# A change to a kernel

A Trainium2 kernel in raw Bass. Each change is traced through the code before it is run; then its result is given, and at the end why.

## The inputs

From the reference program:

~~~python
D_MODEL = 1024
BATCH = 1
SEQ = 256
DEPTH = 2
N_A_LAYERS = DEPTH // 2
N_B_LAYERS = DEPTH - N_A_LAYERS
PLE_DIM = 256
DN_ALPHA = (2.0 * DEPTH) ** 0.25
DN_BETA = (8.0 * DEPTH) ** -0.25
NORM_EPS = 1e-5
ML_HEADS = 8
ML_QK_DIM = D_MODEL // (2 * ML_HEADS)
ML_V_DIM = D_MODEL // ML_HEADS
ML_CHUNK = 64
ML_Q_END = ML_HEADS * ML_QK_DIM
ML_K_END = 2 * ML_HEADS * ML_QK_DIM
ML_V_END = ML_K_END + ML_HEADS * ML_V_DIM
ML_I_END = ML_V_END + ML_HEADS
ML_F_END = ML_I_END + ML_HEADS
ML_IN_COLS = ML_F_END + D_MODEL
MLA_HEADS = 8
MLA_NOPE_DIM = 128
MLA_ROPE_DIM = 64
MLA_V_DIM = 128
MLA_KV_RANK = 256
MLA_Q_RANK = 384
ROPE_THETA = 10000.0
ATTN_BLOCK = 128
PEER_HEADS = 8
PEER_N_KEYS = 128
PEER_N_EXPERTS = PEER_N_KEYS * PEER_N_KEYS
PEER_KEY_DIM = 256
PEER_HALF = PEER_KEY_DIM // 2
PEER_TOPK = 16
PEER_BLOCK = 128
DEPTH_2 = 1
HEAD_DIM = 64
NSA_HEADS = 8
NSA_KV_GROUPS = 2
NSA_REP = NSA_HEADS // NSA_KV_GROUPS
SB_HEADS = 8
CMP_BLOCK = 32
CMP_STRIDE = 16
def setup_inputs(seed=0):
    out = dict(first_inputs(seed))
    for name, value in second_inputs(seed + 1).items():
        if name != "x":
            out[name + "_2"] = value
    return out
def setup_inputs(seed=0):
    import zlib
    import numpy as np
    out = dict(_drawn_inputs(seed))
    spreads = {}
    factors = {'a_hn_g': 3.9,
     'kv_norm_g': 7.589,
     'b_q_norm_g': 8.0,
     'cmp_pos_k_2': 194.782,
     'cmp_pos_v_2': 24.387}
    for name, (base, spread) in spreads.items():
        noise = np.random.default_rng([zlib.crc32(name.encode()), seed]).standard_normal(out[name].shape)
        drawn = base * np.exp(spread * noise) if base else spread * noise
        out[name] = __import__('jax').numpy.asarray(drawn.astype(out[name].dtype))
    for name, factor in factors.items():
        out[name] = (out[name] * factor).astype(out[name].dtype)
    return out
~~~

## The kernel

This version passes the check below. Parts that the changes do not touch are left out, as marked.

~~~python
import math
from contextlib import ExitStack
import numpy as np
import concourse.bass as bass
from concourse import mybir
F32 = mybir.dt.float32
U32 = mybir.dt.uint32
I32 = mybir.dt.int32
ALU = mybir.AluOpType
ACT = mybir.ActivationFunctionType
AX = mybir.AxisListType.X
P = 128
D = 1024
T = 256
TB = T // P
KC = D // P
# ... lines 17 to 20 left out
H = 8
# ... lines 22 to 42 left out
FC = FF // P
SCALE = 1.0 / math.sqrt(HD)
# ... lines 45 to 50 stand in the diff
    with ExitStack() as ctx:
        program(nc, a, out, ctx, dbg or {})
def program(nc, a, out, ctx, dbg):
    def sb(name, shape, dt=F32):
        return ctx.enter_context(nc.sbuf_tensor(name, shape, dt))
    sems = {}
    def sem(name):
        if name not in sems:
            sems[name] = ctx.enter_context(nc.semaphore(name))
        return sems[name]
    ring = sb("ring", [P, NW, SLOT])
    arena = sb("arena", [P, SLOTS * 2 * D])
    qreg = sb("qreg", [P, 4096])
    sreg = sb("sreg", [P, 4096])
    xt = sb("x_tok", [P, TB, D])
    yt = sb("y_tok", [P, TB, D])
    xT = sb("xT", [P, KC, T])
    lnp = sb("lnp", [P, 2, D])
    ident = sb("ident", [P, P])
    identa = sb("identa", [P, P])
    ones = sb("ones", [P, P])
    upper = sb("upper", [P, P])
    maskT = sb("maskT", [P, 384])
    maskS = sb("maskS", [P, 384])
    keep = sb("keep", [P, 384])
    maskQ = sb("maskQ", [P, 384])
    iota16 = sb("iota16", [P, 16])
    bnst = sb("bnst", [P, 2, 6])
    mv = sb("mv", [P, 2])
    var = sb("var", [P, 16])
    sdv = sb("sdv", [P, 16])
    rstd = sb("rstd", [P, 16])
    psum = [ctx.enter_context(nc.psum_tensor(f"bank{b}", [P, 512], F32)) for b in range(8)]
    def carve(region, parts=P):
        at = [0]
        def take(*shape, p=parts):
            n = int(np.prod(shape))
            v = region[0:p, at[0]:at[0] + n]
            at[0] += n
            assert at[0] <= region.shape[1], (at, region.shape)
            if len(shape) > 1:
                names = "abcd"[:len(shape)]
                v = v.rearrange(f"p ({' '.join(names)}) -> p {' '.join(names)}",
                                **{k: s for k, s in zip(names, shape)})
            return v
        return take
    bank_full = [sem(f"bank_full{b}") for b in range(8)]
    bank_free = [sem(f"bank_free{b}") for b in range(8)]
    slot_loaded = [sem(f"slot_loaded{i}") for i in range(NW)]
    place = {}
    uses = [0] * 8
    def full(eng, name):
        b, k = place[name]
        eng.wait_ge(bank_full[b], k + 1)
        return psum[b]
    def moved(eng, name):
        b, k = place[name]
# ... lines 108 to 113 stand in the diff
        def __init__(self, eng, name):
            self.eng, self.sem, self.n = eng, sem(name), 0
# ... lines 116 to 124 left out
    A = dict(qT=c(4, T), kT=c(4, T), v=c(TB, H, 129), og=c(TB, D), h=c(TB, H, 128),
             negM=c(H, 384), Pm=c(2, 384), tm=c(2, 384), hT=c(KC, T), g=c(D))
    c = carve(sreg)
    A.update(sel=c(H, P, p=8), ig=c(T, p=8), xf=c(T, p=8), ax=c(T, p=8), ex=c(T, p=8), lf=c(T, p=8),
             B=c(T, p=8), a=c(T, p=8), M=c(T, p=8), nM=c(T, p=8), m=c(T, p=8))
    c = carve(qreg)
    A.update(acol=c(TB, H), enm=c(TB, H), den=c(2, 2), rden=c(2, 2), st=c(TB * H, 6),
             mu=c(16), t1=c(16), t2=c(16), bif=c(2, p=8))
# ... lines 133 to 146 left out
    eidx = sb("eidx", [P, TB, PAIRS], U32)
    gate = sb("gate", [P, TB, PAIRS])
    gsum = sb("gsum", [P, UH])
    grec = sb("grec", [P, UH])
    idc = sb("idc", [P, SLOTS], U32)
    gcur = sb("gcur", [P, SLOTS])
    dots = sb("dots", [P, SLOTS])
    glu = sb("glu", [P, SLOTS])
# ... lines 155 to 157 left out
    M = dict(knT=c(H, T), v=c(TB, D), qnT=c(H, T), oT=c(H, T), krm=c(4, 2, T), ckvT=c(2, T),
             cqT=c(3, T), R=c(2, 2, T), K12=c(2, T), t=c(4, T))
    c = carve(sreg)
    M.update(E=c(3, 384), PT=c(4, 384), ckv=c(KV_RANK), ckv2=c(KV_RANK))
# ... lines 162 to 167 stand in the diff
    rsum = sb("rsum", [P, 3, 2])
    rrec = sb("rrec", [P, 3, 2])
    c = carve(arena)
    N = dict(qT=c(4, T), ksT=c(2, T), kwT=c(2, T), vs=c(TB, P), vw=c(TB, P), qbT=c(4, T), kbT=c(4, T),
             vb=c(TB, 512), sgm=c(16, T), oaT=c(4, T), obT=c(4, T), g1=c(D), g2=c(D), sbk=c(4, 384),
             sbp=c(2, 384))
    sbk, sbp = N["sbk"], N["sbp"]
    c = carve(qreg)
    N.update(E=c(3, 384), PT=c(4, 384), bh=c(2, 384), dist=c(384))
# ... lines 177 to 183 stand in the diff
    kcv = c(4, T)
    c = carve(arena[:, :])
    F = dict(hid=c(FC, T))
    NX = 8
    @block.tensor
    def _(pe):
        n_open = [0]
        held = set()
        def open_(name):
            b = n_open[0] % 8
            n_open[0] += 1
            k = uses[b]
            uses[b] += 1
            place[name] = (b, k)
            if k:
                pe.wait_ge(bank_free[b], k)
            return psum[b]
        def close(ins, name):
            ins.then_inc(bank_full[place[name][0]], 1)
        def mm(o, l, r, start=True, stop=True):
            return nc.tensor.matmul(o, l, r, start=start, stop=stop)
        nw = [0]
        def take(src, kc, n, p=P):
            i = nw[0]
            nw[0] += 1
            s = i % NW
            rec = dict(kind="w", src=src, slot=s, i=i, kc=kc, n=n, p=p, done=None)
            loads.append(rec)
            pe.wait_ge(slot_loaded[s], 16 * (i // NW + 1))
            v = ring[0:p, s, 0:kc * n].rearrange("p (k n) -> p k n", k=kc)
            return v, rec
# ... lines 215 to 220 stand in the diff
            return w[:, c0:c0 + n].rearrange("(k p) n -> p k n", p=P)
        def featT(name, w, src, cols, kc, rhs=None, m=P):
            o = open_(name)
            for k in range(kc):
                l = w[:, k, cols] if isinstance(cols, slice) else cols(k)
                ins = mm(o[0:m, 0:T], l, src[:, k, :], k == 0, k == kc - 1)
            close(ins, name)
        def tok(name, src, w, tb, n, kc, wk=0, cols=slice(None)):
            o = open_(name)
            for k in range(kc):
                ins = mm(o[:, 0:n], src[:, k, tb * P:(tb + 1) * P], w[:, k, cols], k == 0, k == kc - 1)
            close(ins, name)
        def transposes(name, src, dst_chunks, tbs, ready, base):
            for tb in tbs:
                pe.wait_ge(ready, base + tb + 1)
                for g0 in range(0, dst_chunks, 4):
                    g1 = min(g0 + 4, dst_chunks)
                    nm = f"{name}_{tb}_{g0 // 4}"
                    o = open_(nm)
                    for k in range(g0, g1):
                        ins = nc.tensor.transpose(o[:, (k - g0) * P:(k - g0 + 1) * P],
                                                  src[:, tb, k * P:(k + 1) * P], ident[:, :])
                    close(ins, nm)
        def await_T(name, chunks=KC):
# ... lines 245 to 256 stand in the diff
        w, rec = take(rows(win, A_G, 2 * H), KC, 2 * H)
        featT("gi", w, xT, slice(0, H), KC, m=H)
        featT("gf", w, xT, slice(H, 2 * H), KC, m=H)
# ... lines 260 to 265 stand in the diff
        pe.wait_ge(sem("gates"), 1)
        o = open_("acol")
        for tb in range(TB):
            nc.tensor.transpose(o[:, tb * H:tb * H + H], A["a"][:, tb * P:(tb + 1) * P], ident[0:H, 0:H])
            ins = nc.tensor.transpose(o[:, 16 + tb * H:16 + tb * H + H], A["m"][:, tb * P:(tb + 1) * P],
                                      ident[0:H, 0:H])
        close(ins, "acol")
        for j in range(4):
            o = open_(f"nb{j}")
            for e in range(2):
# ... lines 276 to 285 stand in the diff
                moved(pe, f"q{h // 2}")
                moved(pe, f"k{h // 2}")
            o = open_(f"mS{h}")
            mm(o[:, 0:T], A["kT"][r, h // 2, 0:P], A["qT"][r, h // 2, :])
            close(mm(o[:, T:384], A["kT"][r, h // 2, P:T], A["qT"][r, h // 2, P:T]), f"mS{h}")
        def mO(h):
            moved(pe, f"mS{h}")
            o = open_(f"mO{h}")
            pm = A["Pm"][:, h % 2, :]
            mm(o[:, 0:129], pm[:, 0:P], A["v"][:, 0, h, :])
            mm(o[:, 129:258], pm[:, P:T], A["v"][:, 0, h, :], True, False)
            close(mm(o[:, 129:258], pm[:, T:384], A["v"][:, 1, h, :], False, True), f"mO{h}")
        mS(0)
        mS(1)
        for tb in range(TB):
# ... lines 301 to 303 left out
        for h in range(H):
# ... lines 305 to 307 left out
            if h < 4:
                half, tb = h // TB, h % TB
                if tb == 0:
                    w, rec = take(rows(win, A_O + half * 512, 512), KC, 512)
# ... lines 312 to 321 stand in the diff
            def scores(tb, j):
# ... lines 323 to 326 left out
                o = open_(nm)
                for e in range(4):
                    ch = j * 4 + e
                    ins = mm(o[:, e * P:(e + 1) * P], pq[:, ch, tb * P:(tb + 1) * P], wk[:, 0, ch * P:(ch + 1) * P])
                close(ins, nm)
            for j in range(4):
                w, rec = take(rows(a["peer_w_q"][l], j * 512, 512), KC, 512)
                for e in range(4):
                    featT(f"pq{l}_{j * 4 + e}", w, xT, slice(e * P, (e + 1) * P), KC)
                last_use(rec, f"pq{l}_{j * 4 + 3}")
                if j == 0:
                    wk, rk = take(a["keysT"][l].unsqueeze(1), 1, 2048)
# ... lines 339 to 341 left out
            last_use(rk, f"sc{l}_1_3")
            aux(lnp[:, :, :], a["lnp"][l, 1], "lnp", (sem("x_ready"), TB * xv))
            for tb in range(TB):
                r = l * TB + tb
                nm = [f"pe{l}_{tb}_{half}" for half in range(2)]
                o = [open_(x) for x in nm]
                if r == 0:
                    pe.sem_inc(sem("row_free"), SLOTS)
                def body(it, first=False):
                    for s in range(SLOTS):
                        pe.wait_ge(sem("diag"), r * PAIRS + it * SLOTS + s + 1)
                        for half in range(2):
                            ins = mm(o[half][:, :], diag[:, s, :],
# ... lines 355 to 380 left out
        wd, rec = take(rows(a["kv_w_down_r"], 0, 512), KC, 512)
        for tb in range(TB):
# ... lines 383 to 386 left out
        wq, rec = take(rows(a["b_w_dq"][0], 0, Q_RANK), KC, Q_RANK)
        for tb in range(TB):
            tok(f"cq_{tb}", xT, wq, tb, Q_RANK, KC)
        last_use(rec, "cq_1")
        for tb in range(TB):
# ... lines 392 to 398 left out
        wu, rec = take(rows(a["kv_w_up"], 0, 2048), 2, 2048)
# ... lines 400 to 402 left out
        for half in range(2):
# ... lines 404 to 412 left out
        for half in range(2):
# ... lines 414 to 424 left out
        def lS(h):
# ... lines 426 to 431 left out
            o = open_(f"lS{h}")
            for tb in range(TB):
                c0, n = tb * P, (tb + 1) * P
                ts = slice(tb * P, (tb + 1) * P)
                mm(o[:, c0:c0 + n], M["qnT"][:, h, ts], M["knT"][:, h, 0:n], True, False)
                for e in range(2):
                    ins = mm(o[:, c0:c0 + n], M["R"][:, h // 4, e, ts], M["krm"][:, h % 4, e, 0:n], False, e == 1)
            close(ins, f"lS{h}")
        def lO(h):
# ... lines 441 to 445 left out
            o = open_(f"lO{h}")
            pt = M["PT"][:, h % 4, :]
            mm(o[:, 0:T], M["v"][:, 0, h * P:(h + 1) * P], pt[:, 0:T], True, False)
            close(mm(o[:, P:T], M["v"][:, 1, h * P:(h + 1) * P], pt[:, T:384], False, True), f"lO{h}")
# ... lines 450 to 458 left out
        lO(H - 1)
# ... lines 460 to 483 stand in the diff
        w, rec = take(rows(w_in, 0, 512), KC, 512)
# ... lines 485 to 490 stand in the diff
            o = open_(f"cmp{kv}")
            for g in range(2):
                for k in range(KC):
                    ins = mm(o[0:HD, g * T:(g + 1) * T], wB[:, k, kv * P + g * HD:kv * P + (g + 1) * HD], xT[:, k, :],
                             k == 0, k == KC - 1)
            close(ins, f"cmp{kv}")
# ... lines 497 to 508 stand in the diff
        last_use(rec, "vw1")
        for kv in range(2):
            w, rec = take(a[f"cmp_w1_{'kv'[kv]}_2"][0].rearrange("(l d) m -> d l m", d=HD), 32, P, p=HD)
# ... lines 512 to 516 left out
            o = open_(nm)
            for l in range(32):
                ins = mm(o[:, 0:2 * CW], w[:, l, :], ckin[:, 2 * kv:2 * kv + 2, l, :], l == 0, l == 31)
            close(ins, nm)
            last_use(rec, nm)
        moved(pe, "ch0")
        moved(pe, "ch1")
        o = open_("kc")
        close(mm(o[:, 0:2 * CW], N["w2"][:, 0:2, :].rearrange("p a b -> p (a b)"),
                 N["hid"].rearrange("p g n -> p (g n)")), "kc")
        o = open_("vc")
        close(mm(o[:, 0:HD], N["hidv"].rearrange("p g r n -> p (g r n)"), N["w2"][:, 2, :]), "vc")
        moved(pe, "kc")
        for ch in range(4):
            moved(pe, f"nq{ch}")
        for e in range(2):
            o = open_(f"cS{e}")
            r = slice(e * 64, e * 64 + 64)
            for tb in range(TB):
                for i in range(4):
                    ins = mm(o[:, (tb * 4 + i) * CW:(tb * 4 + i + 1) * CW], N["qT"][r, i, tb * P:(tb + 1) * P],
                             N["kc"][r, i // 2, :])
# ... lines 539 to 550 stand in the diff
        for tb in range(TB):
            ins = nc.tensor.transpose(o[:, tb * P:(tb + 1) * P],
                                      N["cE"][:, tb, :, :].rearrange("p h n -> p (h n)"), ident[:, :])
        close(ins, "cT")
        for nm in ("ks0", "ks1", "kw0", "kw1", "vs0", "vs1", "vw0", "vw1", "vc", "cT"):
            moved(pe, nm)
        def nS(i):
# ... lines 558 to 560 left out
            o = open_(f"nS{i}")
            for tb in range(TB):
                ins = mm(o[:, tb * P:tb * P + (tb + 1) * P], N["qT"][r, h // 2, tb * P:(tb + 1) * P],
                         kT[r, h // 4, 0:(tb + 1) * P])
            close(ins, f"nS{i}")
        def nO(h):
            moved(pe, f"nT{2 * h}")
            moved(pe, f"nT{2 * h + 1}")
            o = open_(f"nO{h}")
            g = h // 4
            r = slice((h % 2) * 64, (h % 2) * 64 + 64)
            mm(o[r, 0:T], N["vcm"][:, h, :], N["cPT"], True, False)
            for j in range(2):
                vv = (N["vw"] if j else N["vs"])
                pt = N["PT"][:, (2 * h + j) % 4, :]
                mm(o[r, 0:T], vv[:, 0, g * HD:(g + 1) * HD], pt[:, 0:T], False, False)
                ins = mm(o[r, P:T], vv[:, 1, g * HD:(g + 1) * HD], pt[:, T:384], False, j == 1)
            close(ins, f"nO{h}")
        for ch in range(4):
            moved(pe, f"bq{ch}")
            moved(pe, f"bk{ch}")
        for tb in range(TB):
# ... lines 583 to 662 left out
        o = {x: open_(f"dn_{x[0]}_{x[1]}") for x in names}
        for j in range(0, FC, 4):
            n = min(4, FC - j)
            w, rec = take(a["w_ffn_down_2"][0][j * P:(j + n) * P, :].rearrange("(k p) n -> p k n", p=P), n, D)
            for x in names:
                for k in range(n):
                    ins = mm(o[x][:, :], F["hid"][:, j + k, x[0] * P:(x[0] + 1) * P],
                             w[:, k, x[1] * 512:x[1] * 512 + 512], j + k == 0, j + k == FC - 1)
                if j + n == FC:
                    close(ins, f"dn_{x[0]}_{x[1]}")
            if j + n < FC:
                ins.then_inc(sem("down_used"), 1)
                rec["done"] = (sem("down_used"), j // 4 + 1)
    @block.sync
    def _(sp):
# ... lines 678 to 680 left out
        for r in loads:
            if r["kind"] == "w":
                if r["i"] >= NW:
                    s, v = done_of[r["i"] - NW]
                    sp.wait_ge(s, v)
                dst = ring[0:r["p"], r["slot"], 0:r["kc"] * r["n"]].rearrange("p (k n) -> p k n", k=r["kc"])
                sp.dma_start(dst, r["src"]).then_inc(slot_loaded[r["slot"]], 16)
                done_of[r["i"]] = r["done"]
            else:
                if r["after"]:
                    sp.wait_ge(*r["after"])
                sp.dma_start(r["dst"], r["src"]).then_inc(r["sem"], 16)
        for tb in range(TB):
            sp.wait_ge(sem("out_ready"), tb + 1)
            sp.dma_start(out[tb * P:(tb + 1) * P, :], yt[:, tb, :]).then_inc(sem("out_done"), 16)
        sp.wait_ge(sem("out_done"), 16 * TB)
# ... lines 697 to 702 stand in the diff
            pool.dma_start(dst, src).then_inc(sem("small"), 16)
        for t, v in ((ident, 0.0), (ones, 1.0), (upper, 1.0), (maskT, 0.0), (maskS, 0.0), (keep, 1.0), (maskQ, 0.0)):
# ... lines 705 to 710 left out
        select(ident[:, :], [[-1, P]], 0, ALU.not_equal, 1.0, 1)
# ... lines 712 to 721 left out
        pool.tensor_scalar(identa[:, :], ident[:, :], ALPHA, None, ALU.mult).then_inc(sem("consts"), 1)
# ... lines 723 to 741 left out
        for tb in range(TB):
            gathers(0, tb)
        pool.wait_ge(sem("x_ready"), TB * 3)
        pool.dma_start(M["cg"], a["kvg"]).then_inc(sem("mla_par"), 16)
        pool.dma_start(M["qg"], a["qng"]).then_inc(sem("mla_par"), 16)
# ... lines 747 to 753 stand in the diff
                          allow_small_or_imprecise_dtypes=True))
        step.go(pool.iota(N["dist"][:, P:384], [[-1, T]], base=P, channel_multiplier=1,
                          allow_small_or_imprecise_dtypes=True))
        for tb in range(TB):
# ... lines 758 to 765 left out
        for tb in range(TB):
# ... lines 767 to 773 left out
        for tb in range(TB):
# ... lines 775 to 784 left out
    def _(act):
        step = Steps(act, "act_step")
        nsq = [0]
        def f(o, i, fn, **kw):
            return nc.scalar.activation(o, i, fn, **kw)
        def evac(name, dst, src=None, fn=ACT.Copy, **kw):
            ps = full(act, name)
            free(f(dst, ps[:, 0:T] if src is None else src(ps), fn, **kw), name)
# ... lines 793 to 796 left out
        def evac_T(name, dst, chunks=KC):
            for tb in range(TB):
                for g in range(-(-chunks // 4)):
# ... lines 800 to 805 stand in the diff
        for ch in range(4):
            evac(f"q{ch}", A["qT"][:, ch, :])
        for ch in range(4):
            evac(f"k{ch}", A["kT"][:, ch, :], scale=QK ** -0.5)
        ps = full(act, "acol")
        step.go(f(A["acol"].rearrange("p b h -> p (b h)"), ps[:, 0:16], ACT.Copy))
        free(f(A["enm"].rearrange("p b h -> p (b h)"), ps[:, 16:32], ACT.Exp, scale=-1.0), "acol")
        for half in range(2):
# ... lines 814 to 816 left out
        for h in range(H):
            act.wait_ge(sem("m_arg"), h + 1)
            f(A["tm"][:, h % 2, :], A["tm"][:, h % 2, :], ACT.Exp).then_inc(sem("m_exp"), 1)
# ... lines 820 to 822 left out
        for half in range(2):
# ... lines 824 to 827 left out
        evac_T("hT", A["hT"])
        for tb in range(TB):
            sqrt(1)
        def peer(l, xv):
# ... lines 832 to 835 left out
            def gate_exp(n):
                act.wait_ge(sem("gate_arg"), l * TB * UNITS + n + 1)
                f(tsv[:, :, :], tsv[:, :, :], ACT.Exp).then_inc(sem("gate_exp"), 1)
# ... lines 839 to 875 left out
        for tb in range(TB):
# ... lines 877 to 879 left out
        for tb in range(TB):
# ... lines 881 to 886 left out
        for half in range(2):
            for tb in range(TB):
                evac(f"kvv_{tb}_{half}", M["v"][:, tb, half * 512:half * 512 + 512], lambda ps: ps[:, :])
        for half in range(2):
            for j in range(4):
                evac(f"qn{half * 4 + j}", M["qnT"][:, half * 4 + j, :])
        def softmax_exp(i, E, ready, done, pool_of):
            act.wait_ge(sem(ready), i + 1)
            for tb in range(TB):
                c0 = tb * P
                c1 = c0 + (tb + 1) * P
                ins = f(E[:, i % 3, c0:c1], E[:, i % 3, c0:c1], ACT.Exp, bias=rmax[:, i % 3, tb:tb + 1],
                        accum_out=rsum[:, i % 3, tb:tb + 1])
                if tb == 0:
                    step.go(ins)
            ins.then_inc(sem(done), 1)
        def lT(h):
            if h >= 4:
                full(act, f"lO{h - 4}")
            evac(f"lT{h}", M["PT"][:, h % 4, :], lambda ps: ps[:, 0:384])
        for h in range(H):
# ... lines 908 to 910 left out
            if h >= 2:
                evac(f"lO{h - 2}", M["oT"][:, h - 2, :])
        lT(H - 1)
        for h in (H - 2, H - 1):
            evac(f"lO{h}", M["oT"][:, h, :])
        for tb in range(TB):
# ... lines 917 to 924 stand in the diff
            for tb in range(TB):
                for g in range(2):
                    ps = full(act, f"{name}_{tb}_{g}")
                    for e in range(4):
                        k = 4 * g + e
                        ins = f(xT[:, k, tb * P:(tb + 1) * P], ps[:, e * P:(e + 1) * P], ACT.Identity,
                                scale=N["gs"][:, j, k:k + 1], bias=N["mod"][:, 2 * j, k:k + 1])
                        if e < 3:
                            step.go(ins)
                    free(ins, f"{name}_{tb}_{g}")
# ... lines 935 to 942 left out
        for tb in range(TB):
# ... lines 944 to 946 left out
        for tb in range(TB):
            ps = full(act, f"vw{tb}")
            step.go(f(N["vw"][:, tb, :], ps[:, 0:P], ACT.Copy))
            free(f(N["ga"][:, tb, :], ps[:, P:152], ACT.Sigmoid), f"vw{tb}")
        evac("ch0", N["hid"], lambda ps: ps[:, 0:2 * CW].rearrange("p (g n) -> p g n", g=2), fn=ACT.Gelu_apprx_tanh)
        evac("ch1", N["hidv"], lambda ps: ps[:, 0:2 * CW].rearrange("p (g n) -> p g n", g=2).unsqueeze(2)
             .broadcast_to([P, 2, 4, CW]), fn=ACT.Gelu_apprx_tanh)
        evac("kc", N["kc"], lambda ps: ps[:, 0:2 * CW].rearrange("p (g n) -> p g n", g=2))
        for ch in range(4):
            evac(f"bq{ch}", N["qbT"][:, ch, :])
        for ch in range(4):
            evac(f"bk{ch}", N["kbT"][:, ch, :])
        for tb in range(TB):
            evac(f"bv{tb}", N["vb"][:, tb, :], lambda ps: ps[:, :])
        act.wait_ge(sem("c_arg"), 1)
        f(N["cE"], N["cE"], ACT.Exp).then_inc(sem("c_exp"), 1)
        evac("cT", N["cPT"])
        def nT(i):
            if i >= 4:
                full(act, f"nO{(i - 4) // 2}")
# ... lines 967 to 973 left out
        def break_logs(h):
            if h:
                act.wait_ge(sem("keep"), h)
            evac(f"bS{h}", sbk[:, 0, :], lambda ps: ps[:, 0:384], scale=SCALE)
            moved(act, f"bS{h}")
            step(f(sbk[:, 1, :], sbk[:, 0, :], ACT.Abs))
            step(f(sbk[:, 1, :], sbk[:, 1, :], ACT.Exp, scale=-1.0))
            f(sbk[:, 1, :], sbk[:, 1, :], ACT.Ln, bias=1.0).then_inc(sem("b_log"), 1)
        def break_exp(h):
            act.wait_ge(sem("b_arg"), h + 1)
            f(sbp[:, h % 2, :], sbp[:, h % 2, :], ACT.Exp).then_inc(sem("broken"), 1)
# ... lines 985 to 1016 left out
    def _(dve):
        v = nc.vector
        step = Steps(dve, "dve_step")
# ... lines 1020 to 1025 left out
        def add_eps(cols, scale, eps):
            v.tensor_scalar(var[:, 0:cols], var[:, 0:cols], scale, eps, ALU.mult, ALU.add
                            ).then_inc(sem("var_ready"), 1)
        def layer_norm(tb, src, frees=()):
            for half in range(2):
                step.go(v.bn_stats(bnst[:, half, :], src[half]))
# ... lines 1032 to 1035 left out
            for half in range(2):
                ins = v.tensor_scalar(yt[:, tb, half * 512:half * 512 + 512], src[half], mv[:, 0:1], rstd[:, 0:1],
                                      ALU.subtract, ALU.mult)
                if frees:
                    free(ins, frees[half])
# ... lines 1041 to 1048 left out
        def residual_norm(name):
            for tb in range(TB):
                for half in range(2):
                    cs = slice(half * 512, half * 512 + 512)
                    ps = full(dve, f"{name}_{tb}_{half}")
                    free(v.scalar_tensor_tensor(yt[:, tb, cs], xt[:, tb, cs], ALPHA, ps[:, :], ALU.mult, ALU.add),
# ... lines 1055 to 1060 stand in the diff
        free(v.tensor_scalar(A["ig"], ps[0:H, 0:T], A["bif"][:, 0:1], None, ALU.add), "gi")
        ps = full(dve, "gf")
        free(v.tensor_scalar(A["xf"], ps[0:H, 0:T], A["bif"][:, 1:2], None, ALU.add), "gf")
# ... lines 1064 to 1069 left out
        step(v.tensor_tensor_scan(A["m"], A["B"], A["ex"], 0.0, ALU.mult, ALU.add))
        step(v.tensor_tensor(A["a"], A["ig"], A["m"], ALU.subtract))
# ... lines 1072 to 1077 stand in the diff
            for e in range(2):
                step.go(v.tensor_tensor(A["negM"][:, 2 * j + e, 0:T], ps[:, e * T:(e + 1) * T], maskT[:, 0:T], ALU.add))
# ... lines 1080 to 1082 left out
            free(ins, nm)
# ... lines 1084 to 1091 left out
        def m_fin(h):
            ps = full(dve, f"mO{h}")
# ... lines 1094 to 1100 left out
            step.go(v.tensor_scalar(A["h"][:, 0, h, :], o2[:, 0, 0:128], r_[:, 0:1], None, ALU.mult))
            free(v.tensor_scalar(A["h"][:, 1, h, :], o2[:, 1, 0:128], r_[:, 1:2], None, ALU.mult), f"mO{h}")
# ... lines 1103 to 1110 stand in the diff
            if h >= 2:
                full(dve, f"mO{h - 2}")
            free(v.tensor_tensor(A["Pm"][:, h % 2, :], A["tm"][:, h % 2, :], ps[:, 0:384], ALU.mult), f"mS{h}")
            if h + 2 < H:
                moved(dve, f"mS{h}")
# ... lines 1116 to 1121 stand in the diff
        step.go(v.tensor_tensor(A["mu"], st[:, :, 1], st[:, :, 4], ALU.add))
        step.go(v.tensor_tensor(A["t1"], st[:, :, 1], st[:, :, 4], ALU.subtract))
# ... lines 1124 to 1132 left out
        for tb in range(TB):
# ... lines 1134 to 1137 left out
            step.wait()
            hv = A["h"][:, tb, :, :].rearrange("p h n -> p (h n)")
# ... lines 1140 to 1146 stand in the diff
                    for i in range(n):
                        step.go(v.match_replace(scores[:, i, :], vals[:, i, 0:8], scores[:, i, :], -3.0e38))
# ... lines 1149 to 1158 left out
        def choose(l, n):
# ... lines 1160 to 1163 left out
            for h in range(UH):
                step.go(v.tensor_tensor(cand[:, h, :].rearrange("p (i j) -> p i j", i=16),
                                        v1[:, 2 * h, :].unsqueeze(2).broadcast_to([P, 16, 16]),
                                        v1[:, 2 * h + 1, :].unsqueeze(1).broadcast_to([P, 16, 16]), ALU.add))
# ... lines 1168 to 1173 left out
            v.tensor_tensor(tsv[:, :, :], tsv[:, :, :], gsum[:, :].unsqueeze(2).broadcast_to([P, UH, 16]),
# ... lines 1175 to 1179 left out
            for e in range(2):
                step(v.tensor_tensor(eq, p12f[:, e, :, :].unsqueeze(3).broadcast_to([P, UH, 16, 16]),
# ... lines 1182 to 1215 left out
        def peer(l):
# ... lines 1217 to 1234 left out
            for tb in range(TB):
# ... lines 1236 to 1239 left out
                src = [full(dve, x)[:, :] for x in nm]
# ... lines 1241 to 1260 left out
        for dst, shift in ((M["w1"], 0.0), (M["w2"], 0.25)):
# ... lines 1262 to 1274 left out
        for tb in range(TB):
            moved(dve, f"ckv_{tb}")
            step.go(v.tensor_tensor_reduce(out=M["oT"][:, tb, :], in0=yt[:, tb, 0:KV_RANK], in1=yt[:, tb, 0:KV_RANK],
                                           scale=1.0, scalar=0.0, op0=ALU.mult, op1=ALU.add,
                                           accum_out=M["ssq"][:, tb:tb + 1]))
# ... lines 1280 to 1289 left out
        for tb in range(TB):
            v.scalar_tensor_tensor((M["ckv"] if tb == 0 else M["ckv2"]), yt[:, tb, 0:KV_RANK], rstd[:, tb:tb + 1], M["cg"],
                                   ALU.mult, ALU.mult).then_inc(sem("ckv_ready"), 1)
        for tb in range(TB):
# ... lines 1294 to 1308 left out
        tt = [M["oT"][:, j, :] for j in range(4)]
# ... lines 1310 to 1318 left out
        for half in range(2):
            for e in range(2):
                ps = full(dve, f"qr{half}_{e}")
                free(v.tensor_copy(M["t"][:, e, :], ps[:, 0:T]), f"qr{half}_{e}")
# ... lines 1323 to 1325 left out
        def sm_max(nm, i, E, scale, bias, ready, before):
            ps = full(dve, nm)
            if before:
                full(dve, before)
            free(v.scalar_tensor_tensor(E[:, i % 3, :], ps[:, 0:384], scale, bias, ALU.mult, ALU.add), nm)
# ... lines 1331 to 1341 left out
        for h in range(H):
            sm_max(f"lS{h}", h, M["E"], MLA_SCALE, maskQ[:, :], "l_max", f"lT{h - 3}" if h >= 3 else None)
# ... lines 1344 to 1350 stand in the diff
            for tb in range(TB):
                step.go(v.tensor_tensor_reduce(out=yt[:, tb, :], in0=xt[:, tb, :], in1=xt[:, tb, :], scale=1.0,
                                               scalar=0.0, op0=ALU.mult, op1=ALU.add, accum_out=var[:, tb:tb + 1]))
# ... lines 1354 to 1356 left out
        dve.wait_ge(sem("x_ready"), TB * 6)
# ... lines 1358 to 1380 stand in the diff
            for g in range(2):
# ... lines 1382 to 1384 left out
                for hf in range(2):
                    ins = v.tensor_tensor(ckin[:, i, hf * 16:hf * 16 + 16, 0:NCMP], base[:, :, hf:hf + NCMP],
                                          pc[:, hf * 16:hf * 16 + 16].unsqueeze(2).broadcast_to([HD, 16, NCMP]), ALU.add)
                    if (g, hf) != (1, 1):
                        step.go(ins)
            ins.then_inc(sem("ckin_ready"), 1)
        ps = full(dve, "vc")
        free(v.tensor_tensor(N["vcm"], ps[:, 0:HD].unsqueeze(1).broadcast_to([P, H, HD]),
                             N["m8"].unsqueeze(2).broadcast_to([P, H, HD]), ALU.mult), "vc")
        cE = N["cE"].rearrange("p b h n -> p (b h) n")
        cmx = N["cmx"].rearrange("p b h -> p (b h)")
        csm = N["csm"].rearrange("p b h -> p (b h)")
        crc = N["crc"].rearrange("p b h -> p (b h)")
        for e in range(2):
            ps = full(dve, f"cS{e}")
            free(v.scalar_tensor_tensor(N["cE"].rearrange("p b (i e) n -> p (b i) e n", e=2)[:, :, e, :],
# ... lines 1401 to 1405 left out
        step(v.tensor_reduce(cmx, cE, AX, ALU.max))
        v.tensor_tensor(cE, cE, cmx.unsqueeze(2).broadcast_to([P, 16, CW]), ALU.subtract).then_inc(sem("c_arg"), 1)
        dve.wait_ge(sem("c_exp"), 1)
        step(v.tensor_reduce(csm, cE, AX, ALU.add))
        step(v.reciprocal(crc, csm))
        for tb in range(TB):
            moved(dve, f"vw{tb}")
            ga = N["ga"][:, tb, :].rearrange("p (h e) -> p h e", e=3)
# ... lines 1414 to 1419 stand in the diff
        def n_item(i):
# ... lines 1421 to 1427 left out
        def break_sums(h):
            z1 = sbp[:, h % 2, :]
            ps = full(dve, f"bL{h}")
            free(v.tensor_tensor(z1, z1, ps[:, 0:384], ALU.add), f"bL{h}")
            moved(dve, f"bL{h}")
            dve.sem_inc(sem("b_arg"), 1)
        def break_keep(h):
            z, z1, lk = sbk[:, 0, :], sbp[:, h % 2, :], sbk[:, 2 + h % 2, :]
            dve.wait_ge(sem("b_log"), h + 1)
            if h >= 2:
                full(dve, f"bO{h - 2}")
# ... lines 1439 to 1474 left out
        for tb in range(TB):
# ... lines 1476 to 1486 left out
        for tb in range(TB):
# ... lines 1488 to 1538 left out
~~~

## The check

Each version is built for the chip and then run in the instruction-level simulator with its race detector on. The run must end, and the outputs must be finite and agree with the reference within bounds. A version can fail by a data race, a semaphore race, a deadlock, NaN or inf, wrong values, a read of memory that it has not written, or a refusal by the build. The simulator fills memory that was never written with NaN and refuses most reads of bytes that still belong to an earlier tile.

## Change 1, to the kernel above

~~~diff
--- before.py
+++ after.py
@@ -45,6 +45,8 @@
 SLOPES = [2.0 ** (-8.0 * (i + 1) / H) for i in range(H)]
 FAR = 1e33
 NEG = -1e30
+ADA_COLS = (0, 1, 2, 3, 6, 7, 8, 9)
+ADA_GATES = (4, 5, 10, 11)
 SLOT = 4096
 NW = 4
 def build(nc, a, out, dbg=None):
@@ -108,6 +110,7 @@
         eng.wait_ge(bank_free[b], k + 1)
     def free(ins, name):
         ins.then_inc(bank_free[place[name][0]], 1)
+    ada_order, ada_at = [], {}
     loads = []
     block = ctx.enter_context(nc.Block())
     class Steps:
@@ -162,6 +165,10 @@
     c = carve(qreg)
     M.update(cq=c(TB, Q_RANK), cg=c(KV_RANK), qg=c(Q_RANK), ang=c(T), cos=c(T), sin=c(T), w1=c(T),
              w2=c(T), w3=c(T), posf=c(T), ssq=c(4), sm=c(2, 8))
+    cT = sb("cT", [P, KC])
+    scT = sb("silu_cT", [P, KC])
+    adac = sb("ada_columns", [P, 4, KC])
+    junk = sb("junk", [P, P])
     posi = sb("posi", [P, T], I32)
     invf = sb("invf", [P, 1])
     rmax = sb("rmax", [P, 3, 2])
@@ -177,7 +184,7 @@
     c = carve(sreg)
     N.update(cb=c(TB, H, CW), cE=c(TB, H, CW), cPT=c(T), vcm=c(H, HD), cdist=c(TB, CW), hid=c(2, CW), hidv=c(2, 4, CW),
              kc=c(2, CW), ga=c(TB, 24), w2=c(3, HD), m8=c(8), rv=c(2), cmx=c(TB, H), csm=c(TB, H),
-             crc=c(TB, H), cT=c(KC), scT=c(KC), mod=c(4, KC), bada=c(4, KC), ng=c(2, KC), gs=c(2, KC),
+             crc=c(TB, H), mod=c(4, KC), bada=c(4, KC), ng=c(2, KC), gs=c(2, KC),
              posc=c(2, 32, p=64))
     c = carve(N["sgm"].rearrange("p a b -> p (a b)"), 64)
     ckin = c(4, 32, CW)
@@ -215,6 +222,19 @@
         def last_use(rec, name):
             b, k = place[name]
             rec["done"] = (bank_full[b], k + 1)
+        def ada_load(j):
+            i = nw[0]
+            nw[0] += 1
+            rec = dict(kind="w", src=rows(a["w_ada_2"][0], j * 512, 512), slot=i % NW, i=i, kc=KC, n=512, p=P, done=None)
+            loads.append(rec)
+            ada_order.append(j)
+            ada_at[j] = (i % NW, 16 * (i // NW + 1), rec)
+        def ada_sum(j):
+            slot, _, rec = ada_at[j]
+            pe.wait_ge(sem("ada_part"), ada_order.index(j) + 1)
+            o = open_(f"ada{j}")
+            close(mm(o[:, :], ones[:, :], ring[:, slot, (KC - 1) * 512:KC * 512]), f"ada{j}")
+            last_use(rec, f"ada{j}")
         def aux(dst, src, key, after=None):
             loads.append(dict(kind="aux", dst=dst, src=src, sem=sem(key), after=after))
         def rows(w, c0, n):
@@ -245,12 +265,17 @@
             for tb in range(TB):
                 for g in range(-(-chunks // 4)):
                     moved(pe, f"{name}_{tb}_{g}")
-        def out_proj(name, srcT, w_dram):
+        def out_proj(name, srcT, w_dram, ada=()):
             for half in range(2):
                 w, rec = take(rows(w_dram, half * 512, 512), KC, 512)
+                if half == 1:
+                    for j in ada:
+                        ada_load(j)
                 for tb in range(TB):
                     tok(f"{name}_{tb}_{half}", srcT, w, tb, 512, KC)
                 last_use(rec, f"{name}_{TB - 1}_{half}")
+            for j in ada:
+                ada_sum(j)
         pe.wait_ge(sem("consts"), 1)
         pe.wait_ge(sem("xT_loaded"), 16)
         win = a["a_w_in"][0]
@@ -260,6 +285,7 @@
         last_use(rec, "gf")
         for nm, c0 in (("q", 0), ("k", H * QK)):
             w, rec = take(rows(win, c0, 512), KC, 512)
+            ada_load(ADA_COLS[nm == "k"])
             for ch in range(4):
                 featT(f"{nm}{ch}", w, xT, slice(ch * P, (ch + 1) * P), KC)
             last_use(rec, f"{nm}3")
@@ -276,10 +302,13 @@
                 ins = mm(o[:, e * T:(e + 1) * T], A["sel"][:, 2 * j + e, :], A["nM"][:, :])
             close(ins, f"nb{j}")
         for half in range(2):
+            ada_sum(ADA_COLS[half])
             w, rec = take(rows(win, A_V + half * 512, 512), KC, 512)
+            ada_load(ADA_COLS[2 + half])
             for tb in range(TB):
                 tok(f"v_{tb}_{half}", xT, w, tb, 512, KC)
             last_use(rec, f"v_1_{half}")
+        ada_sum(ADA_COLS[2])
         def mS(h):
             r = slice((h % 2) * 64, (h % 2) * 64 + 64)
             if h % 2 == 0:
@@ -312,10 +341,12 @@
                 tok(f"og_{tb}_{half}", xT, w, tb, 512, KC)
                 if tb == TB - 1:
                     last_use(rec, f"og_{tb}_{half}")
+            if h == 4:
+                ada_sum(ADA_COLS[3])
         transposes("hT", A["h"].rearrange("p a b c -> p a (b c)"), KC, range(TB), sem("h_ready"), 0)
         await_T("hT")
         aux(lnp[:, :, :], a["lnp"][0, 0], "lnp")
-        out_proj("mix0", A["hT"], a["a_w_out"][0])
+        out_proj("mix0", A["hT"], a["a_w_out"][0], ADA_COLS[4:6])
         def peer(l, xv):
             transposes(f"xT{xv}", xt, KC, range(TB), sem("x_ready"), TB * (xv - 1))
             await_T(f"xT{xv}")
@@ -460,24 +491,9 @@
         for h in range(H):
             moved(pe, f"lO{h}")
         aux(lnp[:, :, :], a["lnp"][1, 0], "lnp", (sem("x_ready"), TB * 2))
-        out_proj("mix1", M["oT"], a["b_w_out"][0])
+        out_proj("mix1", M["oT"], a["b_w_out"][0], ADA_COLS[6:8])
         peer(1, 4)
         ple(1, 5)
-        pe.wait_ge(sem("silu_c"), 1)
-        for j in range(12):
-            w, rec = take(rows(a["w_ada_2"][0], j * 512, 512), KC, 512)
-            part = j // 2
-            nm = f"ada{j}"
-            o = open_(nm)
-            if part in (2, 5):
-                for k in range(KC):
-                    ins = mm(o[:, :], N["scT"][:, k:k + 1].broadcast_to([P, P]), w[:, k, :], k == 0, k == KC - 1)
-            else:
-                for e in range(4):
-                    for k in range(KC):
-                        ins = mm(o[:, e:e + 1], w[:, k, e * P:(e + 1) * P], N["scT"][:, k:k + 1], k == 0, k == KC - 1)
-            close(ins, nm)
-            last_use(rec, nm)
         transposes("xT6", yt, KC, range(TB), sem("xn_ready"), 0)
         await_T("xT6")
         w_in = a["w_in_2r"]
@@ -485,6 +501,7 @@
         for ch in range(4):
             featT(f"nq{ch}", w, xT, slice(ch * P, (ch + 1) * P), KC)
         last_use(rec, "nq3")
+        ada_load(ADA_GATES[0])
         w, rec = take(rows(w_in, 512, 512), KC, 512)
         wB = w
         for kv in range(2):
@@ -497,12 +514,15 @@
         for g in range(2):
             featT(f"ks{g}", w, xT, slice(256 + g * P, 256 + (g + 1) * P), KC)
         last_use(rec, "ks1")
+        ada_load(ADA_GATES[1])
+        ada_sum(ADA_GATES[0])
         w, rec = take(rows(w_in, 1024, 384), KC, 384)
         for g in range(2):
             featT(f"kw{g}", w, xT, slice(g * P, (g + 1) * P), KC)
         for tb in range(TB):
             tok(f"vs{tb}", xT, w, tb, P, KC, cols=slice(2 * P, 3 * P))
         last_use(rec, "vs1")
+        ada_sum(ADA_GATES[1])
         w, rec = take(rows(w_in, 1408, 152), KC, 152)
         for tb in range(TB):
             tok(f"vw{tb}", xT, w, tb, 152, KC)
@@ -539,12 +559,14 @@
             close(ins, f"cS{e}")
         for nm, c0 in (("bq", 1560), ("bk", 2072)):
             w, rec = take(rows(w_in, c0, 512), KC, 512)
+            ada_load(ADA_GATES[2 + (nm == "bk")])
             for ch in range(4):
                 featT(f"{nm}{ch}", w, xT, slice(ch * P, (ch + 1) * P), KC)
             last_use(rec, f"{nm}3")
         w, rec = take(rows(w_in, 2584, 512), KC, 512)
         for tb in range(TB):
             tok(f"bv{tb}", xT, w, tb, 512, KC)
+            ada_sum(ADA_GATES[2 + tb])
         last_use(rec, "bv1")
         pe.wait_ge(sem("cprobs"), 1)
         o = open_("cT")
@@ -697,6 +719,7 @@
     @block.gpsimd
     def _(pool):
         step = Steps(pool, "pool_step")
+        pool.dma_start(cT[:, :], a["cT"]).then_inc(sem("c_loaded"), 16)
         for dst, src in ((xt[:, :, :], a["x"].rearrange("(b p) d -> p b d", p=P)),
                          (A["bif"][:, :], a["bif"]), (A["g"][:, :], a["hng"]),
                          (posi[:, :], a["pos"]), (invf[:, :], a["invf"])):
@@ -747,7 +770,7 @@
         for tb in range(TB):
             gathers(1, tb)
         pool.wait_ge(sem("x_ready"), TB * 5)
-        for dst, src in ((N["cT"], a["cT"]), (N["bada"], a["badaT"]), (N["ng"], a["ngT"]),
+        for dst, src in ((N["bada"], a["badaT"]), (N["ng"], a["ngT"]),
                          (N["posc"], a["posc"]), (N["w2"], a["cmp_w2"]), (N["g1"], a["bg1"]), (N["g2"], a["bg2"])):
             pool.dma_start(dst, src).then_inc(sem("hyb_par"), 16)
         step.go(pool.iota(N["dist"][:, 0:P], [[-1, P]], base=0, channel_multiplier=1,
@@ -800,6 +823,8 @@
                     n = min(4, chunks - 4 * g)
                     evac(f"{name}_{tb}_{g}", dst[:, 4 * g:4 * g + n, tb * P:(tb + 1) * P],
                          lambda ps, n=n: ps[:, 0:n * P].rearrange("p (k t) -> p k t", k=n))
+        act.wait_ge(sem("c_loaded"), 16)
+        f(scT[:, :], cT[:, :], ACT.Silu).then_inc(sem("silu_c"), 1)
         act.wait_ge(sem("abs_ready"), 1)
         step(f(A["ex"], A["ax"], ACT.Exp, scale=-1.0))
         f(A["lf"], A["ex"], ACT.Ln, bias=1.0).then_inc(sem("log1p"), 1)
@@ -917,8 +942,6 @@
             sqrt(1)
         peer(1, 4)
         ple(1, 5)
-        act.wait_ge(sem("hyb_par"), 16 * 7)
-        f(N["scT"], N["cT"], ACT.Silu).then_inc(sem("silu_c"), 1)
         sqrt(2)
         act.wait_ge(sem("mod_ready"), 1)
         def evac_norm(name, j):
@@ -1055,6 +1078,33 @@
                          f"{name}_{tb}_{half}")
                     moved(dve, f"{name}_{tb}_{half}")
                 layer_norm(tb, [yt[:, tb, 0:512], yt[:, tb, 512:1024]])
+        def ada_part(j):
+            slot, loaded, _ = ada_at[j]
+            dve.wait_ge(slot_loaded[slot], loaded)
+            w = ring[:, slot, :].rearrange("p (k n) -> p k n", k=KC)
+            step(v.tensor_scalar(w[:, 0, :], w[:, 0, :], scT[:, 0:1], None, ALU.mult))
+            for k in range(1, KC):
+                ins = v.scalar_tensor_tensor(w[:, k, :], w[:, k, :], scT[:, k:k + 1], w[:, k - 1, :], ALU.mult, ALU.add)
+                if k < KC - 1:
+                    step(ins)
+            ins.then_inc(sem("ada_part"), 1)
+        def ada_column(j):
+            ps = full(dve, f"ada{j}")
+            at = ADA_COLS.index(j)
+            for e in range(4):
+                ins = v.tensor_tensor_reduce(out=junk[:, :], in0=ps[:, e * P:(e + 1) * P], in1=ident[:, :], scale=1.0,
+                                             scalar=0.0, op0=ALU.mult, op1=ALU.add,
+                                             accum_out=adac[:, at // 2, (at % 2) * 4 + e:(at % 2) * 4 + e + 1])
+                if e < 3:
+                    step(ins)
+            free(ins, f"ada{j}")
+            moved(dve, f"ada{j}")
+        def ada_gate(j):
+            i = ADA_GATES.index(j)
+            g = (N["g1"] if i < 2 else N["g2"])[:, (i % 2) * 512:(i % 2) * 512 + 512]
+            ps = full(dve, f"ada{j}")
+            free(v.tensor_tensor(g, ps[:, :], g, ALU.add), f"ada{j}")
+            moved(dve, f"ada{j}")
         dve.wait_ge(sem("small"), 16 * 5)
         v.memset(A["v"][:, :, :, 128:129], 1.0).then_inc(sem("v_ones"), 1)
         ps = full(dve, "gi")
@@ -1072,6 +1122,8 @@
         step(v.tensor_tensor_scan(A["M"], A["a"], A["a"], 0.0, ALU.max, ALU.max))
         step(v.tensor_tensor(A["m"], A["m"], A["M"], ALU.add))
         v.tensor_scalar(A["nM"], A["M"], -1.0, None, ALU.mult).then_inc(sem("gates"), 1)
+        dve.wait_ge(sem("silu_c"), 1)
+        ada_part(ADA_COLS[0])
         for j in range(4):
             nm = f"nb{j}"
             ps = full(dve, nm)
@@ -1103,8 +1155,12 @@
             moved(dve, f"mO{h}")
             for tb in range(TB):
                 step.go(v.bn_stats(A["st"][:, tb * H + h, :], A["h"][:, tb, h, :]))
+        ada_part(ADA_COLS[1])
+        ada_column(ADA_COLS[0])
         m_arg(0)
         m_arg(1)
+        ada_part(ADA_COLS[2])
+        ada_column(ADA_COLS[1])
         for h in range(H):
             dve.wait_ge(sem("m_exp"), h + 1)
             ps = full(dve, f"mS{h}")
@@ -1116,6 +1172,12 @@
                 m_arg(h + 2)
             if h:
                 m_fin(h - 1)
+            if h == 1:
+                ada_column(ADA_COLS[2])
+            if h == 2:
+                ada_part(ADA_COLS[3])
+            if h == 5:
+                ada_column(ADA_COLS[3])
         m_fin(H - 1)
         step.wait()
         st = A["st"]
@@ -1140,7 +1202,11 @@
             step(v.tensor_tensor(hv, hv, A["g"], ALU.mult))
             dve.wait_ge(sem("og_ready"), 1)
             v.tensor_tensor(hv, hv, A["og"][:, tb, :], ALU.mult).then_inc(sem("h_ready"), 1)
+        for j in ADA_COLS[4:6]:
+            ada_part(j)
         residual_norm("mix0")
+        for j in ADA_COLS[4:6]:
+            ada_column(j)
         def top16(vals, idx, scores, n):
             for lo in (0, 8):
                 if lo:
@@ -1344,7 +1410,11 @@
             if h:
                 sm_norm(h - 1, M["E"], "l_exp", "probs")
         sm_norm(H - 1, M["E"], "l_exp", "probs")
+        for j in ADA_COLS[6:8]:
+            ada_part(j)
         residual_norm("mix1")
+        for j in ADA_COLS[6:8]:
+            ada_column(j)
         peer(1)
         ple(1)
         def rms_stats():
@@ -1358,23 +1428,15 @@
         rms_stats()
         for tb in range(TB):
             v.tensor_scalar(yt[:, tb, :], xt[:, tb, :], rstd[:, tb:tb + 1], None, ALU.mult).then_inc(sem("xn_ready"), 1)
-        dve.wait_ge(sem("hyb_par"), 16 * 7)
-        for j in range(12):
-            part, hf = j // 2, j % 2
-            nm = f"ada{j}"
-            ps = full(dve, nm)
-            if part in (2, 5):
-                g = (N["g1"] if part == 2 else N["g2"])[:, hf * 512:hf * 512 + 512]
-                free(v.tensor_tensor(g, ps[:, :], g, ALU.add), nm)
-            else:
-                q = {0: 0, 1: 1, 3: 2, 4: 3}[part]
-                free(v.tensor_tensor(N["mod"][:, q, hf * 4:hf * 4 + 4], ps[:, 0:4], N["bada"][:, q, hf * 4:hf * 4 + 4],
-                                     ALU.add), nm)
-        for j in range(12):
-            moved(dve, f"ada{j}")
+        dve.wait_ge(sem("hyb_par"), 16 * 6)
+        step(v.tensor_tensor(N["mod"], adac[:, :, :], N["bada"], ALU.add))
         step.go(v.scalar_tensor_tensor(N["gs"][:, 0, :], N["mod"][:, 1, :], 1.0, N["ng"][:, 0, :], ALU.add, ALU.mult))
         v.scalar_tensor_tensor(N["gs"][:, 1, :], N["mod"][:, 3, :], 1.0, N["ng"][:, 1, :], ALU.add, ALU.mult
                                ).then_inc(sem("mod_ready"), 1)
+        ada_part(ADA_GATES[0])
+        ada_part(ADA_GATES[1])
+        for j in ADA_GATES[:2]:
+            ada_gate(j)
         dve.wait_ge(sem("hyb_const"), 1)
         for kv in range(2):
             moved(dve, f"cmp{kv}")
@@ -1414,6 +1476,9 @@
             step(v.scalar_tensor_tensor(N["crc"][:, tb, :], N["crc"][:, tb, :], N["rv"][:, tb:tb + 1], ga[:, :, 0],
                                         ALU.mult, ALU.mult))
         v.tensor_tensor(cE, cE, crc.unsqueeze(2).broadcast_to([P, 16, CW]), ALU.mult).then_inc(sem("cprobs"), 1)
+        for j in ADA_GATES[2:]:
+            ada_part(j)
+            ada_gate(j)
         def gcol(i):
             h, e = i // 2, i % 2
             return N["ga"][:, :, h * 3 + 1 + e]
~~~

### Trace

1. The diff, hunk by hunk.
 - Constants: `ADA_COLS` and `ADA_GATES`.
 - Shared list and dict: `ada_order`, `ada_at`.
 - New SBUF tensors `cT`, `scT`, `adac`, `junk`. `cT` and `scT` leave the `sreg` carve.
 - PE: `ada_load` takes a ring slot without waiting for it. `ada_sum` waits on `ada_part`, opens a bank, and multiplies `ones` by the slot's last 512 columns.
 - PE: `out_proj` gains loads and sums. Loads and sums are spread over gates/q/k/v, h == 4, mix0, mix1, nq/ks/vs and bq/bk/bv. The old loop of 12 and its `silu_c` wait go.
 - Pool: `cT` is loaded early on `c_loaded`; the `hyb_par` list falls from 7 to 6.
 - ACT: `Silu` moves to the start, and its `hyb_par` wait goes.
 - DVE: `ada_part`, `ada_column` and `ada_gate` are added and placed. `mod` is formed from `adac`, and the wait is now `16 * 6`.

2. Is the new arithmetic the same product? `ada_part` computes w0·s0, then w[k]·s[k] + w[k-1] up to k = 7, so columns 3584..4095 of the slot hold the per-partition sum. A matmul with `ones` as lhsT sums over the partitions and copies the result to every row. `ada_column` multiplies by `ident` and adds along the row, giving element e*128+p on partition p. For j = 6, `at` = 4, so `adac[:, 2, 0:4]`; the old map had part 3 → q = 2. For j = 9, `at` = 7, so `adac[:, 3, 4:8]`. Values agree.

3. Are the new operands legal? The matmul output is 512 fp32, one bank. `tensor_reduce`-style reads in `ada_column` take one input from PSUM (`ps`) and one from SBUF (`ident`); the Trainium skill's PSUM page allows one PSUM tensor input on VectorE. The scalar `scT[:, k:k+1]` is [P, 1] fp32. Legal.

4. Same-engine hazards in the chain: here DVE needs a wait or an explicit drain between a write and its next read, since by the Trainium skill's VectorE page the automatic DRAIN does not make a same-engine read-after-write safe. `step(ins)` is applied to k = 0..6, and k = 7 carries `then_inc(sem("ada_part"), 1)`. In `ada_column`, `step` separates the writes to `junk`, and `moved` waits for the last one. Closed.

5. First reads of new names. `cT` is written by the Pool DMA on `c_loaded`, and ACT waits 16 before `Silu`. `scT` is covered by `dve.wait_ge(sem("silu_c"), 1)` ahead of the first `ada_part`. `adac` is filled by eight `ada_column` calls before `step(v.tensor_tensor(N["mod"], adac[:, :, :], ...))`. Closed.

6. Does the removed PE wait on `silu_c` leave `N["w2"]` unordered? The remaining list is bada, ng, posc, w2, g1, g2, which is 6 DMAs, and DVE waits `16 * 6`, then raises `mod_ready`. ACT waits `mod_ready` before `evac_norm`, and PE waits for ACT's frees through `await_T("xT6")`. The chain reaches `w2`.

7. Space: four tensors add 32 + 32 + 128 + 512 = 704 bytes per partition. The growth is small, and `SLOTS` is left out, so no total is formed.

8. Ring slots in layer A. Loads: 0 gates, 1 q, 2 ada0, 3 k, 4 ada1, 5 v0, 6 ada2, 7 v1, 8 ada3, 9 and 10 og, 11 and 12 mix0, 13 ada6, 14 ada7. Load 6 (slot 2) waits for ada0's bank_full; PE issues `ada_sum(0)` before take 5. Load 8 (slot 0) waits for ada1's, summed before take 7. DVE's part 0 comes before nb0, and part 1 comes before `m_arg(0)` with load 4 freed by gf. No cycle.

9. Banks in layer A: gi 0, gf 1, q 2-5, k 6,7,0,1, acol 2, nb 3-6, ada0 7, v 0,1, ada1 2, v 3,4, ada2 5, mS0 6, mS1 7. mS1 needs ada0's free, and DVE runs `ada_column(0)` before its loop with no need of mS1. ada2's bank is freed at DVE h = 1, which needs mS1 and mO0. The order of mS/mO in the PE loop is left out (305-307), but ada3 waits on the fourth `ada_part`, raised at DVE h = 2, while PE sums it at h = 4. Nothing printed closes a cycle.

10. mix0 and mix1: DVE does parts before `residual_norm` and columns after. PE sums after its last `tok`. The parts need only loads 13 and 14, whose slots are released by og (9 and 10). The same shape holds for 8 and 9. `ada_order` so far is 0,1,2,3,6,7,8,9 on both engines.

11. Gates 4 and 5: `ada_order.index` gives waits 9 and 10. DVE runs both parts right after `mod_ready`, without needing the PE sums. PE sums ada4 after ks1 and ada5 after vs1. Counting banks from nq0, ada4 reuses nq0's bank and ada5 reuses cmp1's. DVE only calls `moved(dve, f"cmp{kv}")`, so another engine frees cmp; that evacuation itself is left out. No cycle is shown.

12. Gates 10 and 11. PE now reads:
`tok(f"bv{tb}", ...)`, then `ada_sum(ADA_GATES[2 + tb])` inside the same loop. Trip tb = 0: bv0 is issued, then `ada_sum(10)` executes `pe.wait_ge(sem("ada_part"), 11)`, index 10 plus 1. bv1 belongs to trip tb = 1 and is behind that wait in PE's queue.
 Who raises `ada_part` to 11? Earlier parts number 4 + 2 + 2 + 2 = 10. The eleventh is DVE's `for j in ADA_GATES[2:]: ada_part(j)`, placed after the instruction that raises `cprobs`. Can DVE get there without bv1?

13. DVE before that point: `...then_inc(sem("c_arg"), 1)`, then `dve.wait_ge(sem("c_exp"), 1)`, then the sums, `crc` and `cprobs`. So the eleventh part needs `c_exp`.
 ACT raises it in `f(N["cE"], N["cE"], ACT.Exp).then_inc(sem("c_exp"), 1)`. Ahead of it on ACT stand bq, bk, and `for tb in range(TB): evac(f"bv{tb}", ...)`. `evac` begins with `full(act, name)`, a wait for `bank_full` of bv1, which only PE's bv1 close can raise.
 The cycle: PE `ada_sum(10)` waits for DVE's part 11; DVE waits for `c_exp`; ACT waits for bv1; PE has bv1 behind `ada_sum(10)`.

14. Can an extra increment break it? `bank_full` is raised only by `close` on PE, and bv1's wait value is its own k + 1, reached only by that use of the bank. `ada_part` is raised only in the printed function, and all its calls are in the diff. A sequencer wait holds everything behind it on that queue. Before the change PE issued bv0 and bv1 back to back and waited on `cprobs` only afterwards, so the cycle is new. It does not depend on timing.

15. Weighing: the arithmetic, ring reuse and early gates close on the printed lines. The cycle at bv0 is certain on every schedule, stands wholly on printed lines, and nothing earlier was found to fail. The forecast is a hang of PE, ACT and DVE at `ada_sum(10)`.

Verdict before the run: it deadlocks (chance of passing: 2 in 100).

### Result

The version deadlocked.

~~~text
DeadlockException: Deadlock detected!
simulate(): machine quiescent with 25 timeline(s) still parked — deadlock:
  core 0 I-2074: parked on SemWait { wait: SyncWait { sync_type: semaphore, id: 123, ant_name: Some("ada_part"), wait_mode: sem_ge_imm, wait_value: Some(11), wait_reg: None }, receive_overhead_ns: 12 }
  core 0 I-3335: parked on SemWait { wait: SyncWait { sync_type: semaphore, id: 104, ant_name: Some("bank_full4"), wait_mode: sem_ge_imm, wait_value: Some(31), wait_reg: None }, receive_overhead_ns: 0 }
  core 0 I-4995: parked on SemWait { wait: SyncWait { sync_type: semaphore, id: 163, ant_name: Some("bias_used"), wait_mode: sem_ge_imm, wait_value: Some(1), wait_reg: None }, receive_overhead_ns: 35 }
  core 0 I-5791: parked on SemWait { wait: SyncWait { sync_type: semaphore, id: 105, ant_name: Some("bank_full5"), wait_mode: sem_ge_imm, wait_value: Some(31), wait_reg: None }, receive_overhead_ns: 8 }
[cut]
~~~

## Trying a fix

Steps 12 and 13 of the trace found this cycle. `ada_part` at wait value 11 is PE's first wait in `ada_sum(10)`; DVE's eleventh part stands behind `c_exp`, and ACT's `Exp` behind bv1. Both sums must follow the whole bv loop. The message is cut.

~~~diff
--- before.py
+++ after.py
@@ -567,6 +567,7 @@
         for tb in range(TB):
             tok(f"bv{tb}", xT, w, tb, 512, KC)
-            ada_sum(ADA_GATES[2 + tb])
         last_use(rec, "bv1")
+        for j in ADA_GATES[2:]:
+            ada_sum(j)
         pe.wait_ge(sem("cprobs"), 1)
         o = open_("cT")
~~~

bv1 is now issued before any wait for part 11, so ACT reaches `c_exp` and DVE reaches `cprobs` and both parts. DVE's `ada_gate(10)` needs only sum 10, which PE issues before waiting for 12. ada10 and ada11 reuse the banks of bq2 and bq3, and cT that of bk0, all freed by ACT. Ring loads keep their order. The remaining risk is a second fault after this point, mostly in left-out lines. Chance of passing: 87 in 100.

The patched version passed the check.

The run confirms that the cycle was the fault and that no second one hid behind it in this check; the patched version was not run on a chip. The patch cures the fault and gives up only the place of sum 10 between bv0 and bv1. "Both sums must follow the whole bv loop" is too strong: by the printed lines, raising `c_exp` ahead of ACT's bv evacuations would also break the cycle. Of the two sums only sum 10 had to move, since sum 11 already stood behind bv1.

## Why change 1 failed

The deciding rule comes from the code: a wait holds back everything behind it on its queue, and each needed increment stands behind another wait. Before the change PE issued bv0 and bv1 back to back and waited for `cprobs` afterwards, so the late `Exp` was harmless. A chip would hang too, since the Trainium skill's hang page lists an unsatisfiable set of semaphore waits as a cause (not run).

The trace in hindsight. Steps 12 and 13 decided it, and both hold. Step 7 formed no space total. Steps 9 and 11 left their order doubts to unprinted lines, the PE head loop and the cmp evacuation. The failing run built and PE reached its wait for the eleventh part, and the patched version passed, so the simulator results settle those doubts for the build and this check. The trace named no second fault, and none showed.

To carry over. When a wait for another engine's work is inserted into a queue, follow that engine's queue back through every wait before the awaited increment. Check that none of them, directly or through other engines, needs an instruction that stands behind the new wait, such as a later iteration of the same loop.
